# A change to a kernel

A Trainium2 kernel in Tile. Each change is traced through the code before it is run; then its result is given, and at the end why.

## The inputs

From the reference program:

~~~python
D_MODEL = 1024
BATCH = 1
SEQ = 512
DEPTH = 1
N_META = 16
BLOCK = 128
MLA_HEADS = 8
QK_NOPE = 64
QK_ROPE = 32
V_HEAD = 64
Q_LORA = 256
KV_LORA = 128
ROPE_THETA = 10000.0
MLA_WIDTH = MLA_HEADS * V_HEAD
CONV_CH = 512
CONV_K = 31
CONV_WIDTH = CONV_CH
MIX_WIDTH = MLA_WIDTH + CONV_WIDTH
IN_COLS = 2 * CONV_CH + Q_LORA + KV_LORA + QK_ROPE
N_KEYS = 128
N_EXPERTS = N_KEYS * N_KEYS
PEER_HEADS = 8
PEER_DK = 128
PEER_DK_HALF = PEER_DK // 2
PEER_TOPK = 16
PEER_CHUNK = 128
NORM_EPS = 1e-6
N_HEADS = 16
HEAD_DIM = 64
ATTN_WIDTH = N_HEADS * HEAD_DIM
KV_LATENT = 128
IDX_HEADS = 8
IDX_DIM = 64
TOPK_MAX = 256
Q_BLOCK = 128
RNN_WIDTH = 1024
RNN_BLOCKS = 16
RNN_BLOCK_DIM = RNN_WIDTH // RNN_BLOCKS
CONV_WIDTH_2 = 4
LRU_C = 8.0
SPLITS = (ATTN_WIDTH, KV_LATENT, IDX_HEADS * IDX_DIM, IDX_DIM, IDX_HEADS, ATTN_WIDTH, RNN_WIDTH, RNN_WIDTH, 2 * D_MODEL)
IN_WIDTH = sum(SPLITS)
_drawn_inputs = setup_inputs
def setup_inputs(seed=0):
    out = dict(first_inputs(seed))
    for name, value in second_inputs(seed + 1).items():
        if name != "x":
            out[name + "_2"] = value
    return out
def setup_inputs(seed=0):
    import zlib
    import numpy as np
    out = dict(_drawn_inputs(seed))
    spreads = {}
    factors = {'g_q': 3.404,
     'g_conv_ln': 2.803,
     'b_conv_ln': 3.157,
     'g_out_attn': 3.22,
     'g_out_conv': 3.092,
     'g_ffn_norm': 5.393,
     'norm_gain_2': 3.874,
     'b_merge_2': 28.15,
     'kv_norm_gain_2': 8.0,
     'idx_ln_gain_2': 5.772,
     'idx_ln_bias_2': 6.702,
     'conv_b_2': 7.345,
     'b_rg_a_2': 64.0,
     'b_rg_x_2': 64.0,
     'final_norm_gain_2': 31.141}
    for name, (base, spread) in spreads.items():
        noise = np.random.default_rng([zlib.crc32(name.encode()), seed]).standard_normal(out[name].shape)
        drawn = base * np.exp(spread * noise) if base else spread * noise
        out[name] = __import__('jax').numpy.asarray(drawn.astype(out[name].dtype))
    for name, factor in factors.items():
        out[name] = (out[name] * factor).astype(out[name].dtype)
    return out
~~~

## The kernel

This version passes the check below. Parts that the changes do not touch are left out, as marked.

~~~python
from contextlib import ExitStack
import numpy as np
import concourse.bass as bass
import concourse.tile as tile
from concourse import mybir
from concourse._compat import with_exitstack
F32 = mybir.dt.float32
F32R = mybir.dt.float32r
BF16 = mybir.dt.bfloat16
I32 = mybir.dt.int32
U32 = mybir.dt.uint32
AF = mybir.ActivationFunctionType
# ... lines 13 to 15 left out
D = 1024
KC = 8
S = 512
NT = 4
NM = 16
T = NM + S
EPS = 1e-6
NEG = -1.0e30
H1 = 8
H2 = 16
CONV_K = 31
ND = 3
TD = 128 * ND
# ... lines 29 to 35 stand in the diff
MOVED_SET = {(c, k) for c in (3,) for k in range(CONV_K)}
FIRST = (0, 1)
AFTER = {0: (2,), 2: (3,)}
SPREAD = (16, 16, 16, 16)
VECS = (("g_q", 2), ("g_kv", 1), ("conv_w", 4 * CONV_K), ("conv_b", 4), ("g_conv_ln", 4), ("b_conv_ln", 4),
# ... lines 41 to 46 left out
class Val:
    def __init__(self, ring=None, t=None):
        self.ring, self.t, self.slot, self.left, self.end, self.gives = ring, t, None, 0, 0.0, ()
class Ring:
    def __init__(self, tiles, hold=0):
        self.tiles, self.hold = tiles, hold
        self.free = [(0.0, k) for k in range(len(tiles))]
    def __call__(self):
        return Val(self)
class Order:
# ... lines 57 to 59 left out
    def op(self, eng, dur, fn, r=(), w=(), dma=None, bias=0):
        k = len(self.ops)
        opts = [(eng, dur)] if isinstance(eng, str) else list(zip(eng, dur))
        deps, vals = set(), []
        for x in r:
            deps.add(self.writer.get(x))
            self.readers.setdefault(x, []).append(k)
        for x in w:
            deps.add(self.writer.get(x))
            deps.update(self.readers.get(x, ()))
            self.writer[x] = k
            self.readers[x] = []
        deps -= {None, k}
        for x in list(r) + list(w):
            v = x[0] if isinstance(x, tuple) else x
            if v not in vals:
                vals.append(v)
                v.left += 1
        for d in deps:
            self.ops[d]["users"].append(k)
        self.ops.append(dict(n=k + bias, opts=opts, fn=fn, deps=deps, vals=vals, users=[], dma=dma))
    def run(self):
        ops, free, dma, order = self.ops, {}, 0.0, []
# ... lines 83 to 90 left out
        while ready:
# ... lines 92 to 119 left out
            if o["dma"]:
                dma = max(dma, o["t"] + 1.0) + o["dma"]
# ... lines 122 to 143 left out
def hybrid_mla_conv_peer_then_sparse_mla_rglru_kernel(ctx: ExitStack, tc: tile.TileContext, A, out, dbg=None):
    nc = tc.nc
    PE, DVE, ACT, POOL = nc.tensor, nc.vector, nc.scalar, nc.gpsimd
# ... lines 147 to 149 left out
    const = ctx.enter_context(tc.tile_pool(name="const", bufs=1, reuse_waits="tile"))
    dr = ctx.enter_context(tc.tile_pool(name="dr", bufs=1, space=bass.MemoryType.DRAM))
    sm = ctx.enter_context(tc.tile_pool(name="sm", bufs=8, reuse_waits="tile"))
    pss = {}
    def bank(name="ps"):
        return pss["ps"].tile([128, 512], F32, tag="ps", name=name)
# ... lines 156 to 158 left out
    POOL.iota(ii, pattern=[[1, 128]], base=0, channel_multiplier=-1)
    ident = const.tile([128, 128], F32, name="ident")
    DVE.tensor_scalar(ident, ii, 0.0, None, op0=ALU.is_equal)
# ... lines 162 to 164 left out
    DVE.tensor_scalar(cmask, ii, 0.0, NEG, op0=ALU.is_gt, op1=ALU.mult)
    onef = const.tile([128, 128], F32, name="onef")
    DVE.memset(onef, 1.0)
    mhalf = const.tile([128, 8], F32, name="mhalf")
    DVE.memset(mhalf, -0.5)
    vecs = const.tile([128, VEC_COLS], F32, name="vecs")
    junk = const.tile([128, 1024], BF16, name="junk")
# ... lines 172 to 181 left out
    def both(p, *idx):
        return (p[0][idx], p[1][idx])
    def rsqrt(dst, ss, scale, P=128):
# ... lines 185 to 188 left out
    def row_rstd(src, n, P=128):
# ... lines 190 to 197 left out
    def t_act(n):
        return 0.06 + n / 1200
    def t_dve(n, fast=1):
        return (n / fast + 62) / 960
# ... lines 202 to 208 left out
    class Phase(Order):
        def __init__(self, banks, psum):
            super().__init__(tc)
            self.bank = Ring([psum.tile([128, 512], F32, name=f"bank{k}") for k in range(banks)])
            self.raw, self.hi, self.lo = [Ring(x) for x in w_tiles]
        def load(self, dst, ap, src, nbytes, w=None, r=()):
            self.op("SP", 0.5, lambda e: nc.sync.dma_start(ap(), src), w=[w or dst], r=r, dma=nbytes / 360e3)
        def split(self, hi, lo, src, f, n, r, w, scale=None, flex=True, bias=0):
            def h(e):
                a, _, c = f()
# ... lines 219 to 230 left out
        def weights(self, src, cols=1024):
            raw, hi, lo = self.raw(), self.hi(), self.lo()
            self.load(raw, lambda: raw.t[:, :cols], src, 512 * cols)
            self.split(hi, lo, raw, lambda: (hi.t[:, :cols], lo.t[:, :cols], raw.t[:, :cols]), cols, [raw], [hi, lo])
            return hi, lo
        def mm(self, out, bank, n, l, r, start, stop, deps):
            self.op("PE", 3 * t_mm(n), lambda e: mm3(out(), l(), r(), start, stop), r=deps, w=[bank])
# ... lines 238 to 247 left out
        def project(self, src, x, bank=None):
            w = self.weights(src)
            bank = bank or self.bank()
# ... lines 251 to 257 left out
    keep = krt.enter_context(tc.tile_pool(name="keep", bufs=1, side="right", reuse_waits="tile"))
    xk = [keep.tile([128, KC, T], F32R, name=f"xk{k}") for k in range(2)]
    hres = dr.tile([128, NT, D], F32, name="hres")
    xgd = dr.tile([128, D], F32, name="xgd")
# ... lines 262 to 266 left out
    def first_half(P, j, x, deps, r_a):
        w, bk, a = P.weights(A["peer_ut"][j]), P.bank(), r_a()
        for c in range(KC):
            P.mm(lambda: bk.t[:, :TD], bk, TD, lambda c=c: both((w[0].t, w[1].t), slice(None), slice(128 * c, 128 * c + 128)),
                 lambda c=c: both(x(), slice(None), c, slice(0, TD)), c == 0, c == KC - 1, list(w) + deps(c))
        P.op("ACT", t_act(TD), lambda e: ACT.activation(a.t[:, :TD], bk.t[:, :TD], AF.Gelu), r=[bk], w=[a])
        return a
# ... lines 274 to 276 left out
    with ExitStack() as b1:
        pb = b1.enter_context(tc.tile_pool(name="pb", bufs=1, reuse_waits="tile"))
        pz = b1.enter_context(tc.tile_pool(name="ps1", bufs=1, space=PSUM, reuse_waits="tile"))
        P = Phase(6, pz)
        def ring(name, shape, dt, n):
            return Ring([pb.tile(shape, dt, name=f"{name}{k}") for k in range(n)])
# ... lines 283 to 286 left out
        r_f = Ring([d[:, k] for d in dbl for k in range(2)])
        r_f.free = [(0.0, k) for k in range(12, 20)]
# ... lines 289 to 291 left out
        r_st = ring("st", [128, 8], F32, 16)
# ... lines 293 to 307 left out
        def rstd(st, a, b, scale, n=128, k=1):
            P.op("DVE", 0.08, lambda e: DVE.tensor_scalar(st.t[:n, b:b + k], st.t[:n, a:a + k], scale, EPS, op0=ALU.mult,
                                                          op1=ALU.add), r=[(st, a)], w=[(st, b)])
            P.op("Pool", 0.5, lambda e: POOL.tensor_tensor(st.t[:n, b:b + k], st.t[:n, b:b + k], mhalf[:n, :k], op=ALU.pow),
                 w=[(st, b)])
        xs = [wide(k) for k in range(4)] + [wide(5)]
        gm = wide(4)
        X = r_x()
# ... lines 316 to 319 left out
        def wm_load(c2):
            raw = P.raw()
# ... lines 322 to 325 left out
        def load_x(i):
            n, _ = rows_of(i)
# ... lines 328 to 341 left out
        P.op("DVE", 0.2, lambda e: DVE.tensor_scalar(cw, vec("conv_w"), 0.5, None, op0=ALU.mult), r=[vV], w=[vcw])
# ... lines 343 to 347 left out
            P.op("DVE", t_dve(D), lambda e: DVE.scalar_tensor_tensor(x.t[:n], x.t[:n], st.t[:n, 1:2], gm.t[:n], op0=ALU.mult,
                                                                     op1=ALU.mult), r=[(st, 1), gm], w=[x])
# ... lines 350 to 352 left out
        def latents(i):
            (n, c0), b, st, cn, kt, t1, bt = rows_of(i), P.bank(), r_st(), r_f(), r_kt(), r_t1(), P.bank()
            for c in range(KC):
                P.mm(lambda: b.t[:n, :416], b, 416, lambda c=c: both(X.t, slice(None), c, slice(c0, c0 + n)),
                     lambda c=c: [wm[k][c // 4].t[:, 416 * (c % 4):416 * (c % 4) + 416] for k in range(2)],
                     c == 0, c == KC - 1, cols_of(X, c, [i]) + [(wm[k][c // 4], c // 2) for k in range(2)])
            if i < NT:
                P.op("ACT", t_act(256) + 0.1, lambda e: ACT.activation(cn.t[:, :256], b.t[:, :256], AF.Square,
                                                                       accum_out=st.t[:, 0:1]), r=[b], w=[(cn, 0), (st, 0)])
                rstd(st, 0, 2, 1.0 / 256)
                P.op("DVE", t_dve(256), lambda e: DVE.tensor_scalar(cn.t[:, :256], b.t[:, :256], st.t[:, 2:3], None,
                                                                    op0=ALU.mult), r=[b, (st, 2)], w=[(cn, 0)])
            P.op("ACT", t_act(128) + 0.1, lambda e: ACT.activation(cn.t[:n, 256:384], b.t[:n, 256:384], AF.Square,
                                                                   accum_out=st.t[:n, 1:2]), r=[b], w=[(cn, 1), (st, 1)])
            rstd(st, 1, 3, 1.0 / 128, n)
            P.op("DVE", t_dve(128), lambda e: DVE.tensor_scalar(cn.t[:n, 256:384], b.t[:n, 256:384], st.t[:n, 3:4], None,
                                                                op0=ALU.mult), r=[b, (st, 3)], w=[(cn, 1)])
            for q in range(2):
                P.op("DVE", t_dve(32), lambda e, q=q: DVE.tensor_tensor(
                    t1.t[:n, q], b.t[:n, 384:416].rearrange("p (a b) -> p a b", a=2),
                    cst[:n, i, None, 16 * q:16 * q + 16].to_broadcast([n, 2, 16]), op=ALU.mult), r=[b, vcst], w=[(t1, q)])
            for q in range(2):
                P.op("DVE", t_dve(32), lambda e, q=q: DVE.tensor_tensor(
                    kt.t[:n, 2:4, 16 * q:16 * q + 16], t1.t[:n, 0, q, None, :].to_broadcast([n, 2, 16]),
                    t1.t[:n, 1, 1 - q, None, :].to_broadcast([n, 2, 16]), op=ALU.add if q else ALU.subtract),
                    r=[(t1, 0), (t1, 1)], w=[kt])
            def turn_all(e):
                if i < NT:
                    for c in range(2):
                        PE.transpose(bt.t[:, 128 * c:128 * c + 128], cn.t[:, 128 * c:128 * c + 128], ident)
                PE.transpose(bt.t[:, 256:256 + n], cn.t[:n, 256:384], ident[:n, :n])
                PE.transpose(bt.t[:, 384:384 + n], kt.t[:n].rearrange("p a b -> p (a b)"), ident[:n, :n])
            P.op("PE", 0.44, turn_all, r=[(cn, 0), (cn, 1), kt], w=[bt])
            o = slice(c0, c0 + n)
            P.split(None, None, None, lambda: (CK[0].t[:, o], CK[1].t[:, o], bt.t[:, 256:256 + n]), n, [bt, vV],
                    [(CK[0], i), (CK[1], i)], scale=vec("g_kv"))
            P.split(None, None, None, lambda: (r_kT.tiles[0][0][64:, o], r_kT.tiles[0][1][64:, o], bt.t[64:, 384:384 + n]), n,
                    [bt], [(vkr, 0, i), (vkr, 1, i)], flex=False)
            if i < NT:
                oq = slice(128 * i, 128 * i + 128)
                for c in range(2):
                    P.split(None, None, None, lambda c=c: (CQ[c][0].t[:, oq], CQ[c][1].t[:, oq], bt.t[:, 128 * c:128 * c + 128]),
                            n, [bt, vV], [(CQ[c][0], i), (CQ[c][1], i)], scale=vec("g_q", c))
# ... lines 396 to 413 left out
                P.op("DVE", t_dve(264), lambda e, th=th, ba=ba, hf=hf: DVE.scalar_tensor_tensor(
                    hb[m].t[:, 14 + 264 * hf:278 + 264 * hf], th.t[:, :264], 1.0, ba.t[:, :264], op0=ALU.add, op1=ALU.mult),
                    r=[th, ba], w=[(hb[m], hf)])
# ... lines 417 to 421 left out
                P.op("DVE", t_dve(S), lambda e: DVE.tensor_scalar(a.t[:, :S], src(), w1, vec("conv_b", c), op0=ALU.mult,
                                                                  op1=ALU.add), r=r, w=[a], bias=bias)
# ... lines 424 to 426 left out
                P.op("Pool", t_pool(S), lambda e: POOL.tensor_add(a.t[:, :S], a.t[:, :S], t.t[:, :S]), r=[t], w=[a], bias=bias)
            else:
                P.op("DVE", t_dve(S), lambda e: DVE.scalar_tensor_tensor(a.t[:, :S], src(), w1, a.t[:, :S], op0=ALU.mult,
                                                                         op1=ALU.add), r=r, w=[a], bias=bias)
# ... lines 431 to 441 left out
        def head(hd, wq, v, ob):
# ... lines 443 to 448 left out
            P.op("DVE", t_dve(S), lambda e: DVE.tensor_mul(qf.t[:, :S], b.t, ropeq), r=[b, vrope], w=[qf])
# ... lines 450 to 457 left out
            def tile_of(i):
                n, Pt, d, bt = NM + 128 * (i + 1), r_f(), r_st(), P.bank()
# ... lines 460 to 476 left out
                P.op("DVE", t_dve(n), lambda e: DVE.tensor_reduce(d.t[:, 0:1], view(), op=ALU.max,
                                                                  axis=AX.XY if i == NT - 1 else AX.X, negate=True),
                     r=[sp], w=[(d, 0)])
                P.op("ACT", t_act(n) + 0.2, lambda e: ACT.activation(pv_(), view(), AF.Exp, bias=d.t[:, 0:1],
                                                                     accum_out=d.t[:, 1:2]), r=[sp, (d, 0)], w=[Pt, (d, 1)])
                P.op("DVE", 0.08, lambda e: DVE.reciprocal(d.t[:, 2:3], d.t[:, 1:2]), r=[(d, 1)], w=[(d, 2)])
                P.op(["Pool", "DVE"], [0.14 + n / 960, t_dve(n, 2) + 0.4], lambda e: ENG[e].tensor_scalar(
                    Pt.t[:, NM:n], Pt.t[:, NM:n], d.t[:, 2:3], 1.0, op0=ALU.mult, op1=ALU.mult), r=[(d, 2)], w=[Pt])
                P.op(["Pool", "DVE"], [0.16, t_dve(16, 2) + 0.2], lambda e: ENG[e].tensor_scalar(
                    pm[:, i, hd, :], Pt.t[:, :NM], d.t[:, 2:3], 1.0, op0=ALU.mult, op1=ALU.mult), r=[(d, 2), Pt], w=[(vpm, hd, i)])
# ... lines 487 to 513 left out
            P.op("Pool", 2.0, lambda e, k=k: POOL.tensor_copy(r_kT.tiles[1][k][64:], f32(r_kT.tiles[0][k][64:])),
                 r=[(vkr, k, i) for i in range(NT + 1)], w=[(vkr, k, "2")])
# ... lines 516 to 533 left out
            P.op("DVE", t_dve(128), lambda e, k=k: DVE.tensor_copy(
                REP[k].t[:, :128].rearrange("p (a b) -> p a b", a=H1), f32(CK[k].t[:, None, :NM]).to_broadcast([128, H1, NM])),
                r=[(CK[k], NT)], w=[REP[k]])
# ... lines 537 to 539 left out
        P.op("DVE", t_dve(S), lambda e: DVE.tensor_mul(hm.t[:, :S], hm.t[:, :S], bm_.t), r=[bm_], w=[hm])
# ... lines 541 to 551 left out
            P.op("DVE", t_dve(S), lambda e, at=at, bo=bo: DVE.tensor_add(at.t[:, :S], at.t[:, :S], bo.t), r=[bo], w=[at])
# ... lines 553 to 565 left out
            P.op("DVE", 0.08, lambda e: DVE.tensor_scalar(st.t[:, :4], bk.t[:, 0:8:2], scale, EPS, op0=ALU.mult, op1=ALU.add),
                 r=[bk], w=[st])
            P.op("Pool", 0.5, lambda e: POOL.tensor_tensor(st.t[:, :4], st.t[:, :4], mhalf[:, :4], op=ALU.pow), w=[st])
            return st
        def conv_norm():
# ... lines 571 to 575 left out
                P.op("DVE", t_dve(S), lambda e, a=a: DVE.scalar_tensor_tensor(a.t[:, :S], bk.t, -1.0 / 512, a.t[:, :S],
                                                                              op0=ALU.mult, op1=ALU.add), r=[bk], w=[a])
# ... lines 578 to 593 left out
            half = rstd4(sums(acc), 1.0 / 2048)
# ... lines 595 to 631 left out
        vhr, vxg = Val(t=hres), Val(t=xgd)
# ... lines 633 to 652 left out
        def scores_of(m, kw):
# ... lines 654 to 661 left out
            def pair_of_tiles(i2):
                b2, t, u = P.bank(), r_f(), r_f()
                for i in (i2, i2 + 1):
                    P.mm(lambda i=i: b2.t[:, 256 * (i - i2):256 * (i - i2) + 256], b2, 256,
                         lambda i=i: [x.t[:, 128 * i:128 * i + 128] for x in q],
                         lambda: both((kw[0].t, kw[1].t), slice(None), slice(256 * (m % 4), 256 * (m % 4) + 256)),
                         i == i2, i > i2, list(kw) + q)
                P.op("ACT", t_act(S), lambda e: ACT.copy(t.t[:, :S], b2.t), r=[b2], w=[t])
                four = [(sv[:, i2 + k // 2, m, k % 2], si[:, i2 + k // 2, m, k % 2], slice(128 * k, 128 * k + 128)) for k in range(4)]
# ... lines 671 to 683 left out
        for m in range(H1):
            if m % 4 == 0:
                kw = P.weights(A["peer_keys"][m // 4])
            scores_of(m, kw)
        for j in range(JC):
            ahead(P, j, lambda: XP.t, lambda c: cols_of(XP, c, range(ND)), r_f)
        if dbg is not None:
            for i in range(NT):
                for hf in range(2):
                    P.op("SP", 1.0, lambda e, i=i, hf=hf: nc.sync.dma_start(
                        dbg["h1"][:, i, 512 * hf:512 * hf + 512], hh[i][hf].t[:, :S]), r=[hh[i][hf]])
        P.run()
    NB = TD // 32
    gd = dr.tile([NB, 128, 128 * 32], F32, name="gd")
    xres = dr.tile([128, NT, D], F32, name="xres")
    kst = ExitStack()
    keep2 = kst.enter_context(tc.tile_pool(name="keep2", bufs=1, side="right", reuse_waits="tile"))
# ... lines 701 to 706 stand in the diff
    with ExitStack() as rt:
        pr = rt.enter_context(tc.tile_pool(name="pr", bufs=1, reuse_waits="tile"))
        pz = rt.enter_context(tc.tile_pool(name="ps2", bufs=1, space=PSUM, reuse_waits="tile"))
        P = Phase(8, pz)
        def ring(name, shape, dt, n):
            return Ring([pr.tile(shape, dt, name=f"{name}{k}") for k in range(n)])
        r_a, r_s, r_u = ring("a", [128, TD], F32, 3), ring("s", [128, 256], F32, 10), ring("u", [128, 128], U32, 3)
        r_c, r_c1, r_st = ring("c", [128, H1, 16, 16], F32, 3), ring("c1", [128, 4, 256], F32, 1), ring("st", [128, 8], F32, 4)
        r_g, r_o = ring("g", [128, 5, 128], F32, 2), ring("o", [128, 4, 128], F32, 10)
        r_sp = ring("sp", [128, 128, 32], F32, 2)
        i16 = pr.tile([128, 16], F32, name="i16")
        POOL.iota(i16, pattern=[[1, 16]], base=0, channel_multiplier=0, allow_small_or_imprecise_dtypes=True)
        iof = pr.tile([128, 128], F32, name="iof")
        POOL.iota(iof, pattern=[[1, 128]], base=0, channel_multiplier=0, allow_small_or_imprecise_dtypes=True)
        vgd = Val(t=gd)
# ... lines 722 to 725 left out
        def route(i):
# ... lines 727 to 729 left out
            P.op(LO, t_big, lambda e: ENG[e].tensor_tensor(
                cand.t, svi[:, :, 0, :, None].to_broadcast(big), svi[:, :, 1, None, :].to_broadcast(big), op=ALU.add), w=[cand])
# ... lines 732 to 745 left out
            st = r_st()
# ... lines 747 to 775 left out
        def dense_gates(i, srcs):
            bt, gt = P.bank(), r_g()
# ... lines 778 to 781 left out
            P.op("ACT", t_act(384), lambda e: ACT.copy(gt.t[:, :3].rearrange("p a b -> p (a b)"), bt.t[:, :384]), r=[bt], w=[gt])
            P.op("DVE", t_dve(256), lambda e: DVE.tensor_scalar(gt.t[:, 3:5].rearrange("p a b -> p (a b)"), bt.t[:, 128:384], -1.0, None,
                                                                op0=ALU.mult), r=[bt], w=[(gt, "n")])
            for blk in range(4):
# ... lines 786 to 788 left out
                P.op("SP", 0.5, lambda e, sp=sp, blk=blk: nc.sync.dma_start(gd[4 * i + blk], sp.t.rearrange("p a b -> p (a b)")),
                     r=[(sp, q) for q in range(8)], w=[(vgd, i, blk)], dma=5.8)
        def group(i, blk, q, gt, sp):
            oa, ob, bk, t0 = r_o(), r_o(), P.bank(), 32 * blk + 4 * q
            t4 = slice(t0, t0 + 4)
# ... lines 794 to 807 left out
            P.op("ACT", t_act(S), lambda e: ACT.copy(sp.t[:, :, 4 * q:4 * q + 4].rearrange("p j t -> p t j"),
                                                     bk.t.rearrange("p (t j) -> p t j", t=4)), r=[bk], w=[(sp, q)])
        js = iter(range(JC, J0))
        def some(n):
            for _ in range(n):
                j = next(js, None)
                if j is not None:
                    ahead(P, j, lambda: xk, lambda c: [], r_a)
        per = -(-(J0 - JC) // 7)
        for i in range(ND):
            srcs = route(i)
            some(per)
            dense_gates(i, srcs)
            some(per)
# ... lines 822 to 856 stand in the diff
            P.split(None, None, None, lambda: (cT[0][:, o], cT[1][:, o], bt.t[:, :128]), 128, [(bt, 0)],
                    [(vc, 0, i), (vc, 1, i)], scale=vec("kv_norm_gain_2"))
            P.op("DVE", t_dve(128), lambda e: DVE.tensor_scalar(kf.t, bt.t[:, 128:256], vec("idx_ln_gain_2"), vec("idx_ln_bias_2"),
                                                                op0=ALU.mult, op1=ALU.add), r=[(bt, 1)], w=[kf])
            P.split(None, None, None, lambda: (kiT[0][:, o], kiT[1][:, o], kf.t), 128, [kf], [(vk, 0, i), (vk, 1, i)])
        return latents, (vc, vk, vw)
# ... lines 863 to 869 left out
    DVE.tensor_scalar(tl[3], tl[1], 1.0, -1.0, op0=ALU.add, op1=ALU.add)
# ... lines 871 to 882 left out
    with ExitStack() as mn:
        pm_ = mn.enter_context(tc.tile_pool(name="pe", bufs=1, reuse_waits="tile"))
        pz = mn.enter_context(tc.tile_pool(name="ps3", bufs=1, space=PSUM, reuse_waits="tile"))
        P = Phase(2, pz)
        def ring(name, shape, dt, n):
            return Ring([pm_.tile(shape, dt, name=f"{name}{k}") for k in range(n)])
        yb = [[pz.tile([128, 512], F32, name=f"y{i}{hf}") for hf in range(2)] for i in range(ND)]
        vy = [[Val(t=x) for x in y] for y in yb]
        for i in range(ND):
            for hf in range(2):
                P.bank.tiles.append(yb[i][hf])
# ... lines 894 to 901 stand in the diff
        r_wh, r_wl = ring("wh_", [128, TD], F32R, 3), ring("wl_", [128, TD], F32R, 3)
        r_tab, r_j, r_st = ring("tab", [128, 2, D], F32, TABS), ring("j", [128, D], BF16, 1), ring("st", [128, 4], F32, 6)
        items, nxt, q = [], 0, 0.0
        for j in range(J0, 128):
            items.append((j, True))
# ... lines 907 to 910 left out
                q -= 1
        items += [(j, False) for j in range(nxt, J0)]
        NI = len(items)
        vp_, vwo = Val(t=items), Val(t=items)
# ... lines 915 to 920 stand in the diff
                       NB * JG * 32 * 512)
# ... lines 922 to 930 stand in the diff
            P.load(vr, lambda: vr.t, A["peer_vj"][j], 1 << 19)
            P.split(None, None, None, lambda: (vh.t, vl.t, vr.t), D, [vr], [vh, vl])
            P.op("DVE", t_dve(TD), lambda e: DVE.tensor_mul(w.t.rearrange("p (b t) -> p b t", t=32),
                                                            a.t.rearrange("p (b t) -> p b t", t=32), t.t[:, :, j % JG]),
                 r=[a, t], w=[w, vwo])
            P.split(None, None, None, lambda: (wh.t, wl.t, w.t), TD, [w], [wh, wl])
            def second_half(i):
                def f(e):
                    o = slice(128 * i, 128 * i + 128)
# ... lines 940 to 945 left out
        def fetch(k, n):
            tab, st, j = r_tab(), r_st(), r_j()
            P.op("Pool", 1.04, lambda e: POOL.indirect_dma_start(
                out=tab.t.rearrange("p a d -> p (a d)"), out_offset=None, in_=A["peer_tab"],
                in_offset=bass.IndirectOffsetOnAxis(ap=eidx[:, k:k + 1], axis=0)),
                r=[(vp_, n)] if n >= 0 else [], w=[tab], dma=2.92)
            P.op("DVE", t_dve(D), lambda e: DVE.scalar_tensor_tensor(j.t, tab.t[:, 0], 1.0, xg, op0=ALU.mult, op1=ALU.mult,
                                                                     accum_out=st.t[:, 0:1]), r=[tab, vxg], w=[j, (st, 0)])
            P.op("ACT", 0.2, lambda e: ACT.activation(st.t[:, 1:2], st.t[:, 0:1], AF.Gelu), r=[(st, 0)], w=[(st, 1)])
            P.op("DVE", 0.07, lambda e: DVE.tensor_mul(st.t[:, 2:3], st.t[:, 1:2], gates_g[:, k:k + 1]), r=[(st, 1)], w=[(st, 2)])
            P.op("DVE", t_dve(D), lambda e: DVE.scalar_tensor_tensor(hg, tab.t[:, 1], st.t[:, 2:3], hg, op0=ALU.mult, op1=ALU.add),
                 r=[(st, 2), tab], w=[vhg])
        cost = [2.0 if f else 1.0 for _, f in items]
        done, k = 0.0, 0
# ... lines 960 to 965 stand in the diff
            else:
                late.append(second)
            done += cost[n]
            while k < min(128, done / sum(cost) * GRATE * 128):
                fetch(k, n - GLAG)
                k += 1
        assert k == 128
        X = Val(t=xk)
        gn = r_tab()
# ... lines 975 to 981 stand in the diff
                x, vx = (lambda: hg), vhg
            else:
                x, vx = (lambda: xu.t[:, 0]), (xu, 0)
                P.load(vx, x, hres[:, i], 1 << 19, r=[(vp_, NI - 6)])
# ... lines 986 to 989 left out
            P.op(LO, [t_dve(D), t_pool(D)], lambda e: ENG[e].tensor_mul(u(), x(), gn.t[:, 0]), r=[vx, (gn, 0)], w=[(xu, 1)])
            P.op("ACT", t_act(D) + 0.1, lambda e: ACT.activation(junk, x(), AF.Square, accum_out=st.t[:, 0:1]), r=[vx], w=[(st, 0)])
            P.op("ACT", t_act(D) + 0.1, lambda e: ACT.activation(junk, u(), AF.Square, accum_out=st.t[:, 1:2]), r=[(xu, 1)],
                 w=[(st, 1)])
            P.op("DVE", 0.08, lambda e: DVE.tensor_scalar(st.t[:, 2:3], st.t[:, 0:1], EPS / D, EPS * EPS, op0=ALU.mult, op1=ALU.add),
                 r=[(st, 0)], w=[(st, 2)])
            P.op("DVE", 0.08, lambda e: DVE.scalar_tensor_tensor(st.t[:, 3:4], st.t[:, 1:2], 1.0 / D, st.t[:, 2:3], op0=ALU.mult,
                                                                 op1=ALU.add), r=[(st, 1), (st, 2)], w=[(st, 3)])
            P.op("Pool", 0.5, lambda e: POOL.tensor_tensor(st.t[:, 3:4], st.t[:, 3:4], mhalf[:, :1], op=ALU.pow), w=[(st, 3)])
            P.op("DVE", 0.08, lambda e: DVE.tensor_scalar(st.t[:, 4:5], st.t[:, 0:1], 1.0 / D, EPS, op0=ALU.mult, op1=ALU.add),
                 r=[(st, 0)], w=[(st, 4)])
            P.op("Pool", 0.5, lambda e: POOL.tensor_tensor(st.t[:, 4:5], st.t[:, 4:5], mhalf[:, :1], op=ALU.pow), w=[(st, 4)])
            P.op("DVE", t_dve(D), lambda e: DVE.scalar_tensor_tensor(t.t, u(), st.t[:, 3:4], gn.t[:, 1], op0=ALU.mult, op1=ALU.mult),
                 r=[(xu, 1), (st, 3), (gn, 1)], w=[t])
            P.turned(X, lambda c: t.t[:, 128 * c:128 * c + 128], [[t], [t]], 128, 128 * i, i)
            P.op("Pool", 0.14 + D / 960, lambda e: POOL.tensor_scalar(xu.t[:, 0], u(), st.t[:, 4:5], 1.0, op0=ALU.mult, op1=ALU.mult),
                 r=[(xu, 1), (st, 4)], w=[(xu, 0)], bias=300)
# ... lines 1007 to 1019 stand in the diff
        q1 = b2.enter_context(tc.tile_pool(name="q1", bufs=1, reuse_waits="tile"))
        f_tiles = [q1.tile([128, S], F32, name=f"q{k}") for k in range(FS)]
        qst = ExitStack()
        q2 = qst.enter_context(tc.tile_pool(name="q2", bufs=1, reuse_waits="tile"))
        ps_pool = qst.enter_context(tc.tile_pool(name="ps4", bufs=1, space=PSUM, reuse_waits="tile"))
        P = Phase(8, ps_pool)
        P.NEAR = NEAR2
        P.bank.hold = BHOLD
        def ring(name, shape, dt, n):
            return Ring([q2.tile(shape, dt, name=f"{name}{k}") for k in range(n)])
        bias2 = q2.tile([128, NT, S], F32, name="bias2")
# ... lines 1031 to 1037 stand in the diff
        for x in r_v.tiles:
            POOL.memset(f32(x[:, :, :, 64:128]), 0.0)
        def pinned(n):
            v = [r_f() for _ in range(n)]
            for x in v:
# ... lines 1043 to 1052 stand in the diff
            n, r0, bk, rl, s_ = 128 * (i + 1), 64 * (j % 2), P.bank(), r_f(), sidx[i - 1]
            P.mm(lambda: bk.t[:, :n], bk, n,
                 lambda: (q.t[r0:r0 + 64, 0, n - 128:n], q.t[r0:r0 + 64, 1, n - 128:n]),
                 lambda: (kiT[0][r0:r0 + 64, :n], kiT[1][r0:r0 + 64, :n]), True, True, [(q, 0), (q, 1)] + k_last)
            P.op("ACT", t_act(n), lambda e: ACT.activation(rl.t[:, :n], bk.t[:, :n], AF.Relu), r=[bk], w=[rl])
            if j == 0:
                P.op("DVE", t_dve(n, 2), lambda e: DVE.tensor_scalar(s_.t[:, :n], rl.t[:, :n], widx[:, i, 0:1], 0.0,
                                                                     op0=ALU.mult, op1=ALU.add), r=[rl, (vw, i)], w=[s_])
            else:
                P.op("DVE", t_dve(n), lambda e: DVE.scalar_tensor_tensor(s_.t[:, :n], rl.t[:, :n], widx[:, i, j:j + 1],
                                                                         s_.t[:, :n], op0=ALU.mult, op1=ALU.add),
                     r=[rl, (vw, i)], w=[s_])
        def index(m):
            bk, q = P.project(A["w_in_2"][8 + m], xc_), r_q()
# ... lines 1067 to 1070 left out
        def choose(i):
            n, v = 128 * (i + 1), sidx[i - 1]
            P.op("DVE", t_dve(128), lambda e: DVE.tensor_add(v.t[:, n - 128:n], v.t[:, n - 128:n], cmask), w=[v], bias=CHOOSE)
            for k in range(16):
                m8 = r_st()
# ... lines 1076 to 1083 left out
        def part_weights(src):
            raw, g = P.raw(), r_g()
            P.load(raw, lambda: raw.t[:, :256], src, 131072)
            P.split(None, None, None, lambda: (g.t[:, 0], g.t[:, 1], raw.t[:, :256]), 256, [raw], [(g, 0), (g, 1)])
            return g
        def rnn_in(m):
            b, xc, xs, g = P.project(A["w_in_2"][20 + m], xc_), r_f(), r_q(), part_weights(A["w_rg"][m])
            w4 = [cw2[:, 4 * m + q:4 * m + q + 1] for q in range(4)]
            P.op("DVE", t_dve(S), lambda e: DVE.tensor_scalar(xc.t, b.t, w4[3], cb2[:, m:m + 1], op0=ALU.mult,
# ... lines 1093 to 1134 left out
        def head(hd, q, kk, v, PT, ob):
# ... lines 1136 to 1138 left out
            def tile_of(i):
                n, b, L, d, bt = 128 * (i + 1), P.bank(), r_f(), r_st(), P.bank()
# ... lines 1141 to 1146 left out
                P.op("ACT", t_act(n) + 0.2, lambda e: ACT.activation(L.t[:, :n], L.t[:, :n], AF.Exp, scale=-1.0, bias=d.t[:, 0:1],
                                                                     accum_out=d.t[:, 1:2]), r=[(d, 0)], w=[L, (d, 1)])
# ... lines 1149 to 1210 left out
        with ExitStack() as s4:
            po = s4.enter_context(tc.tile_pool(name="po", bufs=1, reuse_waits="tile"))
            ps_pool = s4.enter_context(tc.tile_pool(name="pso", bufs=1, space=PSUM, reuse_waits="tile"))
            P = Phase(8, ps_pool)
            def ring(name, shape, dt, n):
                return Ring([po.tile(shape, dt, name=f"{name}{k}") for k in range(n)])
            r_f = Ring(f_tiles)
            taken = {v.slot for v in hs + of}
            r_f.free = [(0.0, k) for k in range(FS) if k not in taken]
            def kept(vs):
                out_ = [Val(t=v.t) for v in vs]
                for v, o in zip(vs, out_):
                    o.gives = [(r_f, v.slot)]
                return out_
            hs, of = kept(hs), kept(of)
            r_x, r_st = ring("x", [128, S], F32R, 31), ring("st", [128, 4], F32, 4)
            gout = po.tile([128, D], F32, name="gout")
            vgo, vxr = Val(t=gout), Val(t=xres)
# ... lines 1229 to 1233 left out
            def gated(w, x, gate, m):
                b, t, y = P.project(w, x), r_f(), r_f()
                bg = P.project(A["w_in_2"][gate], xc_)
                P.op("ACT", t_act(S) + 0.1, lambda e: ACT.activation(t.t, bg.t, AF.Tanh, scale=0.5, bias=hbm[:, m:m + 1]),
                     r=[bg], w=[t])
                P.op("DVE", t_dve(S), lambda e: DVE.scalar_tensor_tensor(y.t, t.t, 1.0, b.t, op0=ALU.add, op1=ALU.mult),
# ... lines 1240 to 1242 left out
            ms = [gated(A["w_rnn_proj_2"][m], hsx, 44 + m, 8 + m) for m in range(KC)]
            ofx = [parts(v) for v in of]
            mx = []
            def mix(m):
                y, r_ = gated(A["w_attn_proj_2"][m], ofx, 36 + m, m), ms[m]
                P.op(LO, [t_dve(S), t_pool(S)], lambda e: ENG[e].tensor_add(y.t, y.t, r_.t), r=[r_], w=[y])
                hi, lo = r_x(), r_x()
                P.split(None, None, None, lambda: (hi.t, lo.t, y.t), S, [y], [hi, lo], scale=0.5)
                mx.append((hi, lo))
# ... lines 1252 to 1285 stand in the diff
    K, M = w.shape
    return w.reshape(K // 128, 128, M // 128, 128).transpose(2, 1, 0, 3).reshape(M // 128, 128, K)
def _cols(v):
    return v.reshape(-1, 128).T
def _rows(v):
# ... lines 1291 to 1293 left out
def _layout(inp):
# ... lines 1295 to 1315 left out
    o["vecs"] = np.concatenate([v[n] if n in v else _cols(a[n][0]) for n, _ in VECS], 1)
# ... lines 1317 to 1373 left out
~~~

## The check

Each version is built for the chip and then run in the instruction-level simulator with its race detector on. The run must end, and the outputs must be finite and agree with the reference within bounds. A version can fail by a data race, a semaphore race, a deadlock, NaN or inf, wrong values, a read of memory that it has not written, or a refusal by the build. The simulator fills memory that was never written with NaN and refuses most reads of bytes that still belong to an earlier tile. Tile gives a tile its slot at its first write; tiles of one tag take their slots in the order in which the code first writes them, while other ready work may be reordered; a deadlock over slots is found when the kernel is built. The race detector takes semaphore waits and drains, with what follows from them, as order. Queue order serves between TensorE's matmuls and transposes, except in the row-tile case below; on another engine it does not order a compute instruction's write after an earlier compute instruction's read, whatever the distance. It also counts as data races, when nothing orders them, two engines on one PSUM bank and 32-partition quadrant, reads included; two matmuls from different row tiles of one tiling mode into one bank and quadrant; and two Pool instructions in which different Q7 cores both read or both write the same 16 partitions, the cores being counted from each operand's start partition. A wait on an engine's compute instruction covers its earlier compute instructions. Most reads of SBUF or PSUM bytes last written under another tensor's name are refused, padding included.

## Change 1, to the kernel above

~~~diff
--- before.py
+++ after.py
@@ -29,7 +29,7 @@
 JG = 4
 J0, JC = 52, 6
 CHOOSE = -400
-FS, QS, VS, NEAR2, BHOLD, FHOLD, POOLB = 27, 5, 1, 60, 0, 4, 0.4
+FS, QS, VS, NEAR2, BHOLD, FHOLD, POOLB = 26, 5, 1, 60, 0, 4, 0.4
 RNN_FIRST = ((0, 1, 2, 3),)
 RNN_AFTER = {0: (4, 5, 6, 7)}
 LATE, TABS, GRATE, GLAG = 3, 3, 1.03, 4
@@ -701,6 +701,7 @@
     cT = [keep2.tile([128, S], F32R, name=f"cT{k}") for k in range(2)]
     kiT = [keep2.tile([128, S], F32R, name=f"kiT{k}") for k in range(2)]
     widx = keep2.tile([128, NT, 8], F32, name="widx")
+    zs = keep2.tile([128, NT, 200], F32, name="zs")
     gates_g = pp.tile([128, 128], F32, name="gates_g")
     eidx = pp.tile([128, 128], I32, name="eidx")
     vgg, vei = Val(t=gates_g), Val(t=eidx)
@@ -822,35 +823,41 @@
         route(ND)
         some(J0)
         P.run()
-    def latents_of(P, ring, r_s2, X):
-        vc, vk, vw = Val(t=cT), Val(t=kiT), Val(t=widx)
-        r_cn, r_kf = ring("cn", [128, 384], F32, 1), ring("kf", [128, 128], F32, 1)
+    vz = Val(t=zs)
+    def small_of(P, X):
         ws = [P.weights(A["w_small"][q], 800) for q in range(2)]
-        def latents(i):
-            b, st, cn, kf, bt = P.bank(), r_s2(), r_cn(), r_kf(), P.bank()
-            o = slice(128 * i, 128 * i + 128)
+        def small(i):
+            b, o = P.bank(), slice(128 * i, 128 * i + 128)
             for c in range(KC):
                 P.mm(lambda: b.t[:, :200], b, 200, lambda c=c: both(xk, slice(None), c, o),
                      lambda c=c: [x.t[:, 200 * (c % 4):200 * (c % 4) + 200] for x in ws[c // 4]], c == 0, c == KC - 1,
                      list(ws[c // 4]) + cols_of(X, c, [i]))
+            P.op("ACT", t_act(200), lambda e: ACT.copy(zs[:, i], b.t[:, :200]), r=[b], w=[(vz, i)])
+        return small
+    def latents_of(P, ring, r_s2):
+        vc, vk, vw = Val(t=cT), Val(t=kiT), Val(t=widx)
+        r_cn, r_kf = ring("cn", [128, 384], F32, 2), ring("kf", [128, 128], F32, 1)
+        def latents(i):
+            b, st, cn, kf, bt = Val(t=zs[:, i]), r_s2(), r_cn(), r_kf(), P.bank()
+            o = slice(128 * i, 128 * i + 128)
             P.op("DVE", t_dve(8), lambda e: DVE.tensor_scalar(widx[:, i], b.t[:, 192:200], float(8 ** -0.5), 0.125,
-                                                              op0=ALU.mult, op1=ALU.mult), r=[b], w=[(vw, i)])
+                                                              op0=ALU.mult, op1=ALU.mult), r=[(vz, i)], w=[(vw, i)])
             P.op("ACT", t_act(128) + 0.1, lambda e: ACT.activation(cn.t[:, 256:384], b.t[:, :128], AF.Square,
-                                                                   accum_out=st.t[:, 0:1]), r=[b], w=[(cn, 2), (st, 0)])
+                                                                   accum_out=st.t[:, 0:1]), r=[(vz, i)], w=[(cn, 2), (st, 0)])
             P.op("DVE", t_dve(1), lambda e: DVE.tensor_scalar(st.t[:, 1:2], st.t[:, 0:1], 1.0 / 128, EPS,
                                                               op0=ALU.mult, op1=ALU.add), r=[(st, 0)], w=[(st, 1)])
-            P.op("DVE", t_dve(64), lambda e: DVE.bn_stats(st.t[:, 4:10], b.t[:, 128:192]), r=[b], w=[(st, 4)])
+            P.op("DVE", t_dve(64), lambda e: DVE.bn_stats(st.t[:, 4:10], b.t[:, 128:192]), r=[(vz, i)], w=[(st, 4)])
             P.op("DVE", t_dve(6), lambda e: DVE.bn_aggr(st.t[:, 10:12], st.t[:, 4:10]), r=[(st, 4)], w=[(st, 10)])
             P.op("DVE", t_dve(1), lambda e: DVE.tensor_scalar(st.t[:, 2:3], st.t[:, 11:12], EPS, None, op0=ALU.add),
                  r=[(st, 10)], w=[(st, 2)])
             P.op("Pool", 0.6, lambda e: POOL.tensor_tensor(st.t[:, 12:14], st.t[:, 1:3], mhalf[:, :2], op=ALU.pow),
                  r=[(st, 1), (st, 2)], w=[(st, 12)])
             P.op("DVE", t_dve(128), lambda e: DVE.tensor_scalar(cn.t[:, :128], b.t[:, :128], st.t[:, 12:13], None,
-                                                                op0=ALU.mult), r=[b, (st, 12)], w=[(cn, 0)])
+                                                                op0=ALU.mult), r=[(vz, i), (st, 12)], w=[(cn, 0)])
             for d in range(2):
                 P.op("DVE", t_dve(64), lambda e, d=d: DVE.tensor_scalar(
                     cn.t[:, 128 + 64 * d:192 + 64 * d], b.t[:, 128:192], st.t[:, 10:11], st.t[:, 13:14],
-                    op0=ALU.subtract, op1=ALU.mult), r=[b, (st, 10), (st, 12)], w=[(cn, 1)])
+                    op0=ALU.subtract, op1=ALU.mult), r=[(vz, i), (st, 10), (st, 12)], w=[(cn, 1)])
             for d in range(2):
                 P.op("PE", 0.11, lambda e, d=d: PE.transpose(bt.t[:, 128 * d:128 * d + 128], cn.t[:, 128 * d:128 * d + 128],
                                                              ident), r=[(cn, d)], w=[(bt, d)])
@@ -894,8 +901,6 @@
                 vy[i][hf].gives = [(P.bank, len(P.bank.tiles) - 1)]
         hg, xg = pm_.tile([128, D], F32, name="hg"), pm_.tile([128, D], F32, name="xg")
         vhg, vxg, vxr = Val(t=hg), Val(t=xg), Val(t=xres)
-        P.load(vxg, lambda: xg, xgd, 1 << 19)
-        P.load(vhg, lambda: hg, hres[:, ND], 1 << 19)
         r_vr, r_vh, r_vl = ring("vr", [128, D], F32, 2), ring("vh", [128, D], F32R, 3), ring("vl", [128, D], F32R, 3)
         r_gt = {f: ring("gt" + f, [128, NB, JG, 32], F32, 2) for f in "fa"}
         r_a, r_al, r_w = ring("a", [128, TD], F32, 3), ring("al", [128, TD], F32, 3), ring("w", [128, TD], F32, 2)
@@ -915,6 +920,8 @@
         GT = {}
         def item(n):
             j, full = items[n]
+            if full:
+                a = first_half(P, j, lambda: xk, lambda c: [], r_a)
             if j % JG == 0:
                 t = r_gt["f" if full else "a"]()
                 P.load(t, lambda: t.t.rearrange("p b j t -> p b (j t)"), gd[:, :, 32 * j:32 * (j + JG)].rearrange("b i x -> i b x"),
@@ -922,9 +929,7 @@
                 for k in range(JG):
                     GT[j + k] = t
             t = GT[j]
-            if full:
-                a = first_half(P, j, lambda: xk, lambda c: [], r_a)
-            else:
+            if not full:
                 a = r_al()
                 P.load(a, lambda: a.t, actd[j], TD * 512)
             vr, vh, vl, w, wh, wl = r_vr(), r_vh(), r_vl(), r_w(), r_wh(), r_wl()
@@ -960,6 +965,9 @@
         late = []
         for n in range(NI):
             second = item(n)
+            if n == 1:
+                P.load(vxg, lambda: xg, xgd, 1 << 19)
+                P.load(vhg, lambda: hg, hres[:, ND], 1 << 19)
             if n < NI - LATE:
                 for i in range(ND):
                     second(i)
@@ -975,7 +983,7 @@
         for q, name in enumerate(("g_final", "norm_gain_2")):
             P.load((gn, q), lambda q=q: gn.t[:, q], A[name], 1 << 19, r=[(vp_, NI - 8)])
         r_s2 = ring("s2", [128, 16], F32, 8)
-        latents, _ = latents_of(P, ring, r_s2, X)
+        small = small_of(P, X)
         def stream(i):
             xu, t, st = r_tab(), r_t(), r_s2()
             if i == ND:
@@ -1007,13 +1015,12 @@
             P.op("SP", 0.5, lambda e: nc.sync.dma_start(xres[:, i], xu.t[:, 0]), r=[(xu, 0)], w=[(vxr, i)], dma=1.5, bias=300)
         r_t = r_vr
         stream(ND)
-        latents(ND)
+        small(ND)
         for i in range(ND):
             for second in late:
                 second(i)
             stream(i)
-            if i < ND - 1:
-                latents(i)
+            small(i)
         P.run()
     est.close()
     with ExitStack() as b2:
@@ -1031,7 +1038,7 @@
         dump("xT2", xk[0][:, :, :S].bitcast(F32))
         vx, vb = Val(t=xk), Val(t=bias2)
         xc_ = [(lambda c=c: xk[0][:, c, :S], lambda c=c: xk[1][:, c, :S], [vx]) for c in range(KC)]
-        r_f, r_q, r_g = Ring(f_tiles), ring("q2", [128, 2, S], F32R, QS), ring("g2", [128, 2, 256], F32R, 3)
+        r_f, r_q, r_g = Ring(f_tiles), ring("q2", [128, 2, S], F32R, QS), ring("g2", [128, 2, 256], F32R, 2)
         r_f.hold = FHOLD
         r_v, r_PT = ring("v2", [128, 2, NT, 192], F32R, VS), ring("PT", [128, 2, 1664], F32R, 2)
         r_st = ring("st", [128, 16], F32, 16)
@@ -1043,10 +1050,11 @@
                 x.left = 1
             return v
         hs, of = pinned(KC), pinned(KC)
-        latents, (vc, vk, vw) = latents_of(P, ring, r_st, Val(t=xk))
-        latents(ND - 1)
-        k_last = [(vk, k, ND - 1) for k in range(2)]
-        c_last = [(vc, k, ND - 1) for k in range(2)]
+        latents, (vc, vk, vw) = latents_of(P, ring, r_st)
+        for i in (3, 0, 1, 2):
+            latents(i)
+        k_last = [(vk, k, i) for k in range(2) for i in range(NT)]
+        c_last = [(vc, k, i) for k in range(2) for i in range(NT)]
         P.load(vb, lambda: bias2, A["dist"], 1 << 20)
         sidx = [r_f() for _ in range(1, NT)]
         def index_head(q, j, i):
@@ -1252,34 +1260,44 @@
             for m in range(KC):
                 mix(m)
             P.load(vgo, lambda: gout, A["final_norm_gain_2"], 1 << 19, r=[mx[0][0]])
-            def finish(i, bs):
-                x, st = P.raw(), r_st()
-                P.load(x, lambda: x.t, xres[:, i], 1 << 19)
-                for hf in range(2):
-                    P.op("DVE", t_dve(S), lambda e, hf=hf: DVE.tensor_add(
-                        x.t[:, 512 * hf:512 * hf + 512], x.t[:, 512 * hf:512 * hf + 512], bs[hf].t), r=[bs[hf]], w=[x])
-                P.op("ACT", t_act(D) + 0.2, lambda e: ACT.activation(junk, x.t, AF.Square, accum_out=st.t[:, 0:1]),
-                     r=[x], w=[(st, 0)])
-                P.op("DVE", 0.08, lambda e: DVE.tensor_scalar(st.t[:, 1:2], st.t[:, 0:1], 1.0 / D, EPS, op0=ALU.mult, op1=ALU.add),
-                     r=[(st, 0)], w=[(st, 1)])
-                P.op("Pool", 0.5, lambda e: POOL.tensor_tensor(st.t[:, 2:3], st.t[:, 1:2], mhalf[:, :1], op=ALU.pow),
-                     r=[(st, 1)], w=[(st, 2)])
-                P.op("DVE", t_dve(D), lambda e: DVE.scalar_tensor_tensor(x.t, x.t, st.t[:, 2:3], gout, op0=ALU.mult, op1=ALU.mult),
-                     r=[(st, 2), vgo], w=[x])
-                P.op("SP", 0.5, lambda e: nc.sync.dma_start(out[128 * i:128 * i + 128, :], x.t), r=[x], dma=1.4)
-            bs = [[P.bank() for _ in range(2)] for _ in range(NT)]
+            xo, so = [[r_f(), r_f()] for _ in range(NT)], [r_st() for _ in range(NT)]
+            def out_half(i, half, b):
+                x, st, o = xo[i][half], so[i], slice(512 * half, 512 * half + 512)
+                P.load(x, lambda: x.t, xres[:, i, o], 1 << 18, r=[mx[0][0]])
+                P.op("DVE", t_dve(S), lambda e: DVE.tensor_add(x.t, x.t, b.t), r=[b], w=[x])
+                P.op("ACT", t_act(S) + 0.2, lambda e: ACT.activation(junk[:, :S], x.t, AF.Square, accum_out=st.t[:, half:half + 1]),
+                     r=[x], w=[(st, half)])
+            def finish(i):
+                st = so[i]
+                P.op("DVE", 0.08, lambda e: DVE.tensor_scalar(st.t[:, 2:3], st.t[:, 0:1], st.t[:, 1:2], 1.0 / D, op0=ALU.add,
+                                                              op1=ALU.mult), r=[(st, 0), (st, 1)], w=[(st, 2)])
+                P.op("DVE", 0.08, lambda e: DVE.tensor_scalar(st.t[:, 2:3], st.t[:, 2:3], EPS, None, op0=ALU.add), w=[(st, 2)])
+                P.op("Pool", 0.5, lambda e: POOL.tensor_tensor(st.t[:, 3:4], st.t[:, 2:3], mhalf[:, :1], op=ALU.pow),
+                     r=[(st, 2)], w=[(st, 3)])
+                for half in range(2):
+                    x, o = xo[i][half], slice(512 * half, 512 * half + 512)
+                    P.op("DVE", t_dve(S), lambda e, x=x, o=o: DVE.scalar_tensor_tensor(
+                        x.t, x.t, st.t[:, 3:4], gout[:, o], op0=ALU.mult, op1=ALU.mult), r=[(st, 3), vgo], w=[x])
+                    P.op("SP", 0.5, lambda e, x=x, o=o: nc.sync.dma_start(out[128 * i:128 * i + 128, o], x.t), r=[x], dma=0.7)
             for half in range(2):
-                for c2 in range(4):
-                    w = P.weights(A["w_out_2"][half, c2])
-                    for cc in range(2):
-                        c = 2 * c2 + cc
+                bs = [P.bank() for _ in range(NT)]
+                def run_half(half, bs):
+                    def product(w, c, i):
+                        P.mm(lambda: bs[i].t, bs[i], S,
+                             lambda: both((mx[c][0].t, mx[c][1].t), slice(None), slice(128 * i, 128 * i + 128)),
+                             lambda: both((w[0].t, w[1].t), slice(None), slice(512 * (c % 2), 512 * (c % 2) + 512)),
+                             c == 0, c == KC - 1, list(w) + list(mx[c]))
+                    w4 = [P.weights(A["w_out_2"][half, c2]) for c2 in range(4)]
+                    for c in range(4):
                         for i in range(NT):
-                            P.mm(lambda i=i, half=half: bs[i][half].t, bs[i][half], S,
-                                 lambda c=c, i=i: both((mx[c][0].t, mx[c][1].t), slice(None), slice(128 * i, 128 * i + 128)),
-                                 lambda w=w, cc=cc: both((w[0].t, w[1].t), slice(None), slice(512 * cc, 512 * cc + 512)),
-                                 c == 0, c == KC - 1, list(w) + list(mx[c]))
-            for i in range(NT):
-                finish(i, bs[i])
+                            product(w4[c // 2], c, i)
+                    for i in range(NT):
+                        for c in range(4, KC):
+                            product(w4[c // 2], c, i)
+                        out_half(i, half, bs[i])
+                        if half:
+                            finish(i)
+                run_half(half, bs)
             P.run()
     krt.close()
 def _chunks(w):
~~~

### Trace

1. The diff, hunk by hunk.
- FS goes from 27 to 26, so there is one [128, 512] F32 tile less in `f_tiles`.
- `zs` [128, NT, 200] F32 is added to `keep2`.
- `latents_of` is split. `small_of` does the matmuls and an ACT copy from a PSUM bank to `zs`. `latents_of` now reads `zs`, and ring `cn` goes from 1 to 2.
- The loads of `xg` and `hg` leave the head of the main phase.
- In `item`, `first_half` moves ahead of the gate load.
- The loads of `xg` and `hg` reappear in the item loop under `if n == 1`.
- The tail calls `small` for all four tiles, and `latents(3, 0, 1, 2)` runs in the next phase. `k_last` and `c_last` now cover all i.
- `g2` goes from 3 to 2.
- The output stage runs in halves, with `xo` from `r_f`, `so` from `r_st`, and four weight sets per half.

2. Space. `zs` adds 4 × 200 × 4 = 3200 bytes per partition. In the last large phase FS gives back 2048, `g2` gives back 2 × 256 × 4 = 2048, and `cn` adds 1536, for a net of +640. The main phase loses `cn` (1536) and `kf` (512), for a net of +1152. The route phase gains 3200. The totals cannot be formed because parts of the pools are left out, so this stays an open but small risk.

3. `zs` writes and reads. Is every row written before it is read? `small(ND)` and then `small(i)` for i = 0, 1, 2 write `zs[:, i]` with `w=[(vz, i)]`. The next phase reads `b = Val(t=zs[:, i])` with `r=[(vz, i)]`. That Order starts with no writer for it, but the whole earlier phase is emitted by its `P.run()` before this one, and Tile tracks the tile itself. Every column read (0:128, 128:192, 192:200) lies within the 200 that are written. The ACT copy from PSUM to SBUF is legal, as are the DVE reads of `zs`. This closes.

4. `small` and PSUM. It takes one bank where the old code took two. Its matmuls depend on `cols_of(X, c, [i])`, which `P.turned(X, ..., i)` in `stream(i)` writes. `stream(i)` comes before `small(i)` for each i, with ND first. This closes.

5. `kiT`, `cT` and `widx` in the sparse phase. `latents` writes `(vk, 0, i)`, `(vk, 1, i)`, `(vc, 0, i)` and `(vc, 1, i)` for i = 3, 0, 1, 2. `k_last` lists all eight `vk` keys, so `index_head`, which reads `kiT[..][:n]`, waits for each of them. `widx` is read under `(vw, i)`, which is written under the same key. The readers of `cT` are left out. The printed part closes on the list comprehension.

6. `item`. `a = first_half(...)` for a full item and `a = r_al()` otherwise set one local each, and both come before the multiply that uses `a`. The gate tile `t` is taken from `GT[j]` after the load. Only the numbering of the ops changes, so there is nothing here.

7. The moved loads. Who writes `xg` and `hg` before the first read? The loop reads:
`second = item(n)`, then `if n == 1: P.load(vxg, ...); P.load(vhg, ...)`, then the second halves, then `done += cost[n]` and `while k < min(128, done / sum(cost) * GRATE * 128): fetch(k, n - GLAG)`.
The question is whether `fetch` can run in trip n = 0. `items` begins with `(J0, True)`, so `cost[0]` = 2.0. There are 128 − 52 = 76 full items and 52 others, and the sum is 152 + 52 = 204. At n = 0 `done` is 2.0, and 2 / 204 × 1.03 × 128 = 1.29. The loop admits k = 0 (0 < 1.29) and k = 1 (1 < 1.29), then stops at k = 2. Two fetches are therefore recorded before the loads.

8. What the Order makes of it. `fetch(0, -4)` has an empty `r` for the gather. Its DVE op reads `tab.t[:, 0]` and `xg` with `r=[tab, vxg]`. `vxg` was created just above as `Val(t=xg)`, and this phase has no writer for it yet, so `self.writer.get(x)` gives None and no dependency arises. The last op of the fetch computes `hg = tab·s + hg` with `w=[vhg]`, and also has no earlier writer.
At n = 1 `P.load(vxg, ...)` enters with `deps.update(self.readers.get(x, ()))`, so the load must come after the two fetch readers. Likewise the load of `hg` follows the two writes of `hg`. No reordering in `run` can place the loads first, because the dependency points the other way.

9. Could other bytes back those reads? `xg` and `hg` are fresh tiles of `pm_`, `pm_.tile([128, D], F32, name="hg")`, and after the removal no printed line writes them earlier. The name `xgd` is the DRAM tensor, not this tile. So the first accesses are a read of `xg` never written, and a read of `hg` never written by the same two fetches. The old code had the loads ahead of the loop, and that order is what the diff removed.
A further effect would be that the `hg` load overwrites the contributions of gathers 0 and 1, so the values would be short as well, but that comes later. By n = 1, `done` = 4.0 gives 2.58, so `fetch(2)` comes after the loads and is sound.

10. Output stage, briefly. Each half uses four banks out of eight. `product` binds `w`, `c` and `i` as parameters, and `bs` comes from `run_half`, so no late binding goes wrong. For each bank i, c = 0 starts and c = 7 stops. `st` is [128, 4], and columns 0 to 3 are used. `finish(i)` is called only at half 1, after both sums. `xo` takes eight slots of 26, and its loads wait on `mx[0][0]`. The size of the weight ring is left out. Two live sets suffice for either c range, so no fault is seen.

11. `g2` at 2 and FS at 26 narrow the rings. How many are live at once in the heads is left out, so neither is judged.

12. Weighing. The fault in steps 7 to 9 holds on every schedule, since the recorded dependencies force the two early fetches before the loads. It is met in the main phase, ahead of anything in the later phases. The first sign to be expected is the DVE reading `xg`, a tile with no write before it, so a read of unwritten memory. NaN in `hg`, or a builder that stops at a tile read before its first write, are the lesser alternatives.

Verdict before the run: it reads memory that it has not written, or goes out of bounds (chance of passing: 4 in 100).

### Result

The version read memory that it had not written, or went out of bounds.

~~~text
RuntimeError: Attempt to read data for sbuf tensor xg_6145 (id: 141) accessed memory that's potentially conflicting with
  - r3_118 (line 282, id: 30)
  - a2_3418 (line 713, id: 94)
  - s0_3419 (line 713, id: 95)
  - s1_3420 (line 713, id: 96)
~~~

## Trying a fix

Steps 7 to 9 found it: the refused read of xg_6145 (id 141) is an early fetch's, its bytes still carrying r3_118, a2_3418, s0_3419 and s1_3420. Recording both loads at n == 0 puts them before every fetch, yet still behind the first item.

~~~diff
--- before.py
+++ after.py
@@ -966,5 +966,5 @@
         for n in range(NI):
             second = item(n)
-            if n == 1:
+            if n == 0:
                 P.load(vxg, lambda: xg, xgd, 1 << 19)
                 P.load(vhg, lambda: hg, hres[:, ND], 1 << 19)
~~~

With both loads recorded in trip 0, ahead of the fetch loop, fetches 0 and 1 depend on them through vxg and vhg, and no gathered term in hg is overwritten. No tile or ring changes size, and the failing version was already built and placed. The schedule shifts slightly. The remaining risk lies in the later code that the failing run never reached: the reads of zs and the output stage in halves, both of which look sound. Chance of passing: 86 in 100.

The patched version passed the check.

The pass confirms that recording both loads before the first fetch removes the refused read; the patched version was not run on a chip. The patch cures the fault and leaves `first_half` and the rest of item 0 ahead of the loads. It gives up only their place behind trip 0's second halves and fetches and behind item 1. No other printed place shows the same slip. No run tested the change's other hunks alone, so none of them is proven by itself.

## Why change 1 failed

The rule comes from the code: `Order.op` takes dependencies only on ops already recorded, so a load recorded after its reader is ordered behind it instead of supplying it. The check's refusal of another tile's bytes exposes this. Before the change, both loads were recorded ahead of the item loop. A chip would be harmed (not run): by the code, two gathers use stale `xg`, and the `hg` load then discards their contribution.

The trace in hindsight. Step 7 decided it, with step 8 showing that no reordering can put the loads first; both hold.

The item count of 52 and "By n = 1, `done` = 4.0" rest on left-out lines that fill `items`. The verdict needs neither, since any `done` above zero admits `fetch` for k = 0 in trip 0; the count of two fetches needs the first. The later loss in `hg` named in step 9 is real and absent from the patched version, where the load precedes every fetch. Step 9 is wrong that both fetches read an unwritten `hg`: only fetch 0 does, since fetch 1 reads what fetch 0 wrote there. Both do read the unwritten `xg`.

The pass of the patched version settles, for the simulator, the doubts on space, on the smaller `g2` and `FS`, and on the left-out readers of `cT`.

To carry over. When a load is moved into a loop under a trip condition, run the loop's other guards for the trips before it: where an order builder takes dependencies only from writers already recorded, a reader recorded first runs unprotected.
